# A change to a kernel

A Trainium2 kernel in raw Bass. Each change is traced through the code before it is run; then its result is given, and at the end why.

## The inputs

From the reference program:

~~~python
D_MODEL = 1024
BATCH = 1
SEQ = 1024
DEPTH = 1
SB_HEADS = 8
SB_HEAD_DIM = D_MODEL // SB_HEADS
SB_WIDTH = SB_HEADS * SB_HEAD_DIM
SB_BLOCK = 128
HG_HEADS = 8
HG_KEY_DIM = 128
HG_VAL_DIM = D_MODEL // HG_HEADS
HG_KEY_WIDTH = HG_HEADS * HG_KEY_DIM
HG_VAL_WIDTH = HG_HEADS * HG_VAL_DIM
HG_CHUNK = 64
N_BRANCHES = 2
RMS_EPS = 1e-6
IN_WIDTHS = (SB_WIDTH, SB_WIDTH, SB_WIDTH, SB_WIDTH,
             HG_KEY_WIDTH, HG_KEY_WIDTH, HG_VAL_WIDTH, HG_VAL_WIDTH,
             N_BRANCHES * D_MODEL)
IN_WIDTH = sum(IN_WIDTHS)
kernel_name = "hybrid_stickbreak_hgrn2_gated"
_drawn_inputs = setup_inputs
def setup_inputs(seed: int = 0) -> dict:
    key = jax.random.key(seed)
    ks = jax.random.split(key, 11)
    f32 = jnp.float32
    x = jax.random.normal(ks[0], (BATCH, SEQ, D_MODEL), f32)
    norm_g = 1.0 + 0.02 * jax.random.normal(ks[1], (DEPTH, D_MODEL), f32)
    w_in = jax.random.normal(ks[2], (DEPTH, D_MODEL, IN_WIDTH), f32) * D_MODEL ** -0.5
    b_gate = 0.1 * jax.random.normal(ks[3], (DEPTH, N_BRANCHES * D_MODEL), f32)
    lb_logits = 0.5 * jax.random.normal(ks[4], (DEPTH + 1, HG_HEADS, HG_KEY_DIM), f32)
    hg_norm_g = 1.0 + 0.02 * jax.random.normal(ks[5], (DEPTH, HG_HEADS, HG_VAL_DIM), f32)
    w_sb_proj = jax.random.normal(ks[6], (DEPTH, SB_WIDTH, D_MODEL), f32) * SB_WIDTH ** -0.5
    w_hg_proj = jax.random.normal(ks[7], (DEPTH, HG_VAL_WIDTH, D_MODEL), f32) * HG_VAL_WIDTH ** -0.5
    w_out = jax.random.normal(ks[8], (DEPTH, D_MODEL, D_MODEL), f32) * D_MODEL ** -0.5
    final_norm_g = 1.0 + 0.02 * jax.random.normal(ks[9], (D_MODEL,), f32)
    return {"x": x, "norm_g": norm_g, "w_in": w_in, "b_gate": b_gate, "lb_logits": lb_logits,
            "hg_norm_g": hg_norm_g, "w_sb_proj": w_sb_proj, "w_hg_proj": w_hg_proj,
            "w_out": w_out, "final_norm_g": final_norm_g}
def setup_inputs(seed=0):
    import zlib
    import numpy as np
    out = dict(_drawn_inputs(seed))
    spreads = {}
    factors = {'norm_g': 4.786,
     'b_gate': 4.224,
     'lb_logits': 3.246,
     'hg_norm_g': 8.0,
     'final_norm_g': 2.849}
    for name, (base, spread) in spreads.items():
        noise = np.random.default_rng([zlib.crc32(name.encode()), seed]).standard_normal(out[name].shape)
        drawn = base * np.exp(spread * noise) if base else spread * noise
        out[name] = __import__('jax').numpy.asarray(drawn.astype(out[name].dtype))
    for name, factor in factors.items():
        out[name] = (out[name] * factor).astype(out[name].dtype)
    return out
~~~

## The kernel

This version passes the check below. Parts that the changes do not touch are left out, as marked.

~~~python
from contextlib import ExitStack
import concourse.bass as bass
from concourse import mybir
F32 = mybir.dt.float32
F32R = mybir.dt.float32r
BF16 = mybir.dt.bfloat16
I32 = mybir.dt.int32
ACT = mybir.ActivationFunctionType
ALU = mybir.AluOpType
P = 128
D = 1024
S = 1024
KT = D // P
NT = S // P
HEADS = 8
HALF = S // 2
SLOTS = 16
EPS = 1e-6
SB_SCALE = float(P) ** -0.5
LEVELS = 7
CONSTANTS = 9 + 2 * LEVELS
SBUF_BASE = 16512
SB_Q, SB_K, SB_V, SB_Z, HG_Q, HG_F, HG_I, HG_Z, GATES = range(9)
HEAD_PANELS = (SB_Q, SB_K, HG_Q, HG_F, SB_Z, HG_Z, SB_V, HG_I)
PANEL_SLOT = (0, 1, 0, 1, 0, 1, 2, 3)
GATE_STEP = HEADS
N_GATE_PANELS = 2 * D // P
N_HEAD_PANELS = HEADS * len(HEAD_PANELS)
SB_PANEL0 = N_HEAD_PANELS + N_GATE_PANELS
HG_PANEL0 = SB_PANEL0 + D // P
OUT_PANEL0 = HG_PANEL0 + D // P
TAIL_SLOT0 = 10 * SLOTS
HEAD_SPLITS = {0: 1, 2: 2, 4: 3, 6: 4, 8: 5, 10: 6, 11: 7, 12: 8}
GATE_SPLITS = {0: 1, 2: 2, 4: 3, 6: 4, 8: 5, 10: 6, 12: 7, 14: 8}
OUT_COLUMNS = (0, 2, 3, 1, 4, 5, 6, 7)
QK_SLOT = {0: 0, 1: 1, 2: 2, 3: 3, 5: 4, 7: 5, 9: 6, 11: 7}
TR_SLOT = {1: 0, 2: 1, 3: 2, 4: 3, 7: 4, 9: 5, 11: 6, 13: 7}
PV_SLOT = {2: 0, 3: 1, 4: 2, 5: 3, 8: 4, 10: 5, 12: 6, 14: 7}
def tr_group(j, part):
    return j if j < 4 else 4 + 2 * (j - 4) + part
def need(engine, semaphore, value):
    if isinstance(value, int) and value <= 0:
        return
    engine.wait_ge(semaphore, value)
def build(nc, x, norm_g, w_in, b_gate, lb_logits, hg_norm_g, w_sb, w_hg, w_out, final_g, out):
    ctx = ExitStack()
    with ctx:
        def sem(name):
            return ctx.enter_context(nc.semaphore(name))
        def place(name, offset, free, dt=F32):
            return nc.alloc_sbuf_tensor_at(name, [P] + list(free), dt, offset=SBUF_BASE + offset)
        KB = 1024
        hT_hi = place("hT_hi", 0, [KT, S], F32R)
        hT_lo = place("hT_lo", 32 * KB, [KT, S], F32R)
        ohg_hi = place("ohg_hi", 0, [KT, S], F32R)
        ohg_lo = place("ohg_lo", 32 * KB, [KT, S], F32R)
        wo_hi = place("wo_hi", 0, [4, KT, P], F32R)
        wo_lo = place("wo_lo", 16 * KB, [4, KT, P], F32R)
        x_again = place("x_again", 32 * KB, [NT, D])
# ... lines 60 to 62 left out
        WORK = 104 * KB
        SET = 36 * KB
        def in_sets(name, at, free):
            return [place(f"{name}{i}", WORK + i * SET + at * KB, free) for i in range(2)]
# ... lines 67 to 82 left out
        ident = place("ident", at, [P])
# ... lines 84 to 86 left out
        ng = place("ng", at, [KT])
        lb = place("lb", at + 32, [HEADS])
# ... lines 89 to 92 left out
        rstd = place("rstd", at + 224, [NT])
        lb_in = place("lb_in", at + 256, [2, HEADS])
        before = place("before", at + 320, [P], BF16)
        not_before = place("not_before", at + 576, [P], BF16)
        x_tok = place("x_tok", WORK, [NT, D])
        square_dump = place("square_dump", WORK + 32 * KB, [D])
        osb_hi = place("osb_hi", WORK, [KT, S], F32R)
        osb_lo = place("osb_lo", WORK + 32 * KB, [KT, S], F32R)
# ... lines 101 to 103 left out
        res = place("res", WORK + 64 * KB, [NT, D])
        gate_in = place("gate_in", WORK + 96 * KB, [2, HALF])
# ... lines 106 to 108 left out
        osb_d = nc.dram_tensor("osb_d", (HEADS, P, 2, S), F32, kind="Internal").ap()
        ohg_d = nc.dram_tensor("ohg_d", (HEADS, P, 2, S), F32, kind="Internal").ap()
        gate_d = nc.dram_tensor("gate_d", (N_GATE_PANELS, P, S), F32, kind="Internal").ap()
        banks = ctx.enter_context(nc.psum_tensor("banks", [P, 8, HALF], F32))
# ... lines 113 to 117 left out
        x_in = [sem(f"x_in{i}") for i in range(NT)]
        small_in = sem("small_in")
        const_made = sem("const_made")
        ss_done = sem("ss_done")
        rms_x = sem("rms_x")
        rstd_ready = sem("rstd_ready")
        xn_ready = sem("xn_ready")
        xT_done = sem("xT_done")
        hT_hi_ready = sem("hT_hi_ready")
        hT_ready = sem("hT_ready")
        lb_step = sem("lb_step")
        w_loaded = [sem("w_loaded0"), sem("w_loaded1")]
        w_hi_ready = sem("w_hi_ready")
        w_ready = sem("w_ready")
        proj_done = sem("proj_done")
# ... lines 133 to 147 left out
        sb_stored = sem("sb_stored")
# ... lines 149 to 163 left out
        hg_split = sem("hg_split")
        hg_stored = sem("hg_stored")
        gate_made = sem("gate_made")
        gate_stored = [sem("gate_stored0"), sem("gate_stored1")]
        osb_in = sem("osb_in")
        ohg_in = sem("ohg_in")
        gate_loaded = [sem("gate_loaded0"), sem("gate_loaded1")]
# ... lines 171 to 173 left out
        y_ready = sem("y_ready")
# ... lines 175 to 177 left out
        res_ready = sem("res_ready")
# ... lines 179 to 183 left out
        block = ctx.enter_context(nc.Block())
        def halfs(t, b):
            return t[:, b * HALF:(b + 1) * HALF]
        def out_weights(column):
            if column < 4:
                return w_hi[:, column, :, :], w_lo[:, column, :, :]
            return wo_hi[:, column - 4, :, :], wo_lo[:, column - 4, :, :]
        def by_rows(w):
            return w.rearrange("(k p) e -> p k e", p=P)
        @block.sync
        def _(sp):
            for i in range(NT):
                sp.dma_start(x_tok[:, i, :], x[0, i * P:(i + 1) * P, :]).then_inc(x_in[i], 16)
            def load_panel(n_before, parity, source, first):
                need(sp, w_ready, n_before)
                sp.dma_start(w_raw[:, parity, :, :], by_rows(source)[:, :, bass.ds(first, P)]).then_inc(w_loaded[parity], 16)
            def load_head(h):
                for p, group in enumerate(HEAD_PANELS):
                    load_panel(8 * h + p - 1, p % 2, w_in[0], group * D + h * P)
            load_head(0)
            load_head(1)
            with sp.Fori(0, 3) as i:
                load_head(2 * i + 2)
                load_head(2 * i + 3)
            for p in range(N_GATE_PANELS):
                load_panel(N_HEAD_PANELS + p - 1, p % 2, w_in[0], GATES * D + p * P)
            for first, source in ((SB_PANEL0, w_sb[0]), (HG_PANEL0, w_hg[0])):
                with sp.Fori(0, D // P // 2) as i:
                    for c in range(2):
                        load_panel(2 * i + (first + c - 1), c, source, (2 * i + c) * P)
            for e, column in enumerate(OUT_COLUMNS):
                load_panel(OUT_PANEL0 + e - 1, e % 2, w_out[0], column * P)
                if e == 3:
                    sp.wait_ge(proj_done, TAIL_SLOT0 + 4 * KT)
                    for i in range(NT):
                        sp.dma_start(x_again[:, i, :], x[0, i * P:(i + 1) * P, :]).then_inc(x_again_in, 16)
                    sp.wait_ge(gated, 4 * KT)
                    sp.dma_start(fg[:, :], final_g.rearrange("(a n) -> a n", a=1).broadcast_to([P, D])).then_inc(fg_in, 16)
            for i in range(NT):
                sp.wait_ge(normed, i + 1)
                sp.dma_start(out[0, i * P:(i + 1) * P, :], res[:, i, :]).then_inc(stored, 16)
            sp.wait_ge(stored, 16 * NT)
        @block.gpsimd
        def _(pool):
            nc.gpsimd.memset(ident[:, :], 0.0).then_inc(const_made, 1)
            nc.gpsimd.memset(mean_w[:, :], 1.0 / P).then_inc(const_made, 1)
            nc.gpsimd.memset(kappa[:, S:S + 1], 1.0).then_inc(const_made, 1)
            nc.gpsimd.memset(level_mask[:, :, :], 1.0).then_inc(const_made, 1)
            nc.gpsimd.memset(before[:, :], 1.0).then_inc(const_made, 1)
            nc.gpsimd.memset(not_before[:, :], 0.0).then_inc(const_made, 1)
            pool.wait_ge(const_made, 6)
            nc.gpsimd.affine_select(out=ident[:, :], in_=ident[:, :], compare_op=ALU.not_equal, fill=1.0,
                                    base=0, pattern=[[-1, P]], channel_multiplier=1).then_inc(const_made, 1)
            nc.gpsimd.affine_select(out=before[:, :], in_=before[:, :], compare_op=ALU.is_gt, fill=0.0,
                                    base=0, pattern=[[-1, P]], channel_multiplier=1).then_inc(const_made, 1)
            nc.gpsimd.affine_select(out=not_before[:, :], in_=not_before[:, :], compare_op=ALU.is_gt, fill=1.0,
                                    base=0, pattern=[[-1, P]], channel_multiplier=1).then_inc(const_made, 1)
            made = 9
            for level in range(LEVELS):
                size = 1 << level
                pairs = P // 2 // size
                view = level_mask[:, level, :].rearrange("p (i b) -> p i b", b=size)
                nc.gpsimd.affine_select(out=view, in_=view, compare_op=ALU.is_ge, fill=0.0, base=0,
                                        pattern=[[-2 * size, pairs], [0, size]], channel_multiplier=1).then_inc(const_made, 1)
                made += 1
                pool.wait_ge(const_made, made)
                nc.gpsimd.affine_select(out=view, in_=view, compare_op=ALU.is_gt, fill=0.0, base=size,
                                        pattern=[[2 * size, pairs], [0, size]], channel_multiplier=-1).then_inc(const_made, 1)
                made += 1
            pool.wait_ge(const_made, made)
            def split(n, parity, slot):
                pool.wait_ge(w_hi_ready, n + 1)
                nc.gpsimd.tensor_tensor(w_lo[:, slot, :, :], w_raw[:, parity, :, :],
                                        w_hi[:, slot, :, :].bitcast(F32), ALU.subtract).then_inc(w_ready, 1)
            def split_out(e):
                pool.wait_ge(w_hi_ready, OUT_PANEL0 + e + 1)
                hi, lo = out_weights(OUT_COLUMNS[e])
                nc.gpsimd.tensor_tensor(lo, w_raw[:, e % 2, :, :], hi.bitcast(F32), ALU.subtract).then_inc(w_ready, 1)
            def step(h, splits):
                for u in range(SLOTS):
                    if u in splits:
                        p = splits[u]
                        slot = PANEL_SLOT[p] if splits is HEAD_SPLITS and p < 8 else p % 2
                        split(8 * h + p, p % 2, slot)
            split(0, 0, 0)
            step(0, HEAD_SPLITS)
            step(1, HEAD_SPLITS)
            with pool.Fori(0, 3) as i:
                step(2 * i + 2, HEAD_SPLITS)
                step(2 * i + 3, HEAD_SPLITS)
            step(GATE_STEP, GATE_SPLITS)
            step(GATE_STEP + 1, GATE_SPLITS)
            with pool.Fori(0, 2 * KT // 2) as i:
                split(2 * i + (SB_PANEL0 + 1), 1, 1)
                split(2 * i + (SB_PANEL0 + 2), 0, 0)
            for e in range(1, KT):
                split_out(e)
        @block.scalar
        def _(act):
            with nc.allow_non_contiguous_dma(reason="gains and biases, one value to a partition"):
                for dst, src in ((ng[:, :], norm_g[0].rearrange("(k p) -> p k", p=P)),
                                 (bg[:, :], b_gate[0].rearrange("(k p) -> p k", p=P)),
                                 (hgn[:, :], hg_norm_g[0].rearrange("h p -> p h")),
                                 (lb_in[:, 0, :], lb_logits[0].rearrange("h p -> p h")),
                                 (lb_in[:, 1, :], lb_logits[1].rearrange("h p -> p h"))):
                    act.dma_start(dst, src).then_inc(small_in, 16)
            def split(parity, slot, loads_before):
                act.wait_ge(w_loaded[parity], 16 * loads_before + 16)
                nc.scalar.activation(w_hi[:, slot, :, :], w_raw[:, parity, :, :], ACT.Copy).then_inc(w_hi_ready, 1)
            for i in range(NT):
                act.wait_ge(x_in[i], 16)
                need(act, ss_done, i)
                nc.scalar.activation(square_dump[:, :], x_tok[:, i, :], ACT.Square,
                                     accum_out=rstd[:, i:i + 1]).then_inc(ss_done, 1)
            act.wait_ge(ss_done, NT)
            nc.scalar.activation(rstd[:, :], rstd[:, :], ACT.Sqrt, scale=1.0 / D, bias=EPS).then_inc(rms_x, 1)
            for g in range(SLOTS):
                b, k = g // KT, g % KT
                act.wait_ge(xT_done, g + 1)
                if g == 0:
                    act.wait_ge(small_in, 16 * 5)
                nc.scalar.activation(halfs(hT_hi[:, k, :], b), banks[:, g % 8, :], ACT.Copy,
                                     scale=ng[:, k:k + 1]).then_inc(hT_hi_ready, 1)
            act.wait_ge(lb_step, 1)
            nc.scalar.activation(lb[:, :], lb_in[:, 0, :], ACT.Sigmoid).then_inc(lb_step, 1)
            split(0, 0, 0)
            def evacuate(h, u, s):
                p, b = u // 2, u % 2
                act.wait_ge(proj_done, 16 * h + u + 1)
                if u == 0:
                    need(act, sb_split, 2 * (h - 1))
                group = HEAD_PANELS[p]
                if group in (SB_Q, SB_K):
                    nc.scalar.activation(halfs((qT if group == SB_Q else kT)[s], b), pj[b], ACT.Copy).then_inc(proj_free[b], 1)
                elif group == HG_F:
                    nc.scalar.activation(halfs(forget[s], b), pj[b], ACT.Sigmoid).then_inc(proj_free[b], 1)
                elif group in (SB_V, HG_I):
                    t = 2 * (u - 12)
                    nc.scalar.activation(vv[s][:, t:t + 2, :, :], pj[b].rearrange("p (t g e) -> p t g e", t=2, g=2),
                                         ACT.Copy).then_inc(proj_free[b], 1)
                else:
                    dst = {HG_Q: hq, SB_Z: zT, HG_Z: hzT}[group][s]
                    nc.scalar.activation(halfs(dst, b), pj[b], ACT.Sigmoid).then_inc(proj_sig, 1)
            def make_gate(r, u):
                p, b = u // 2, u % 2
                act.wait_ge(proj_done, 16 * (GATE_STEP + r) + u + 1)
                if r == 0 and u == 0:
                    act.wait_ge(sb_split, 2 * (HEADS - 1))
                need(act, gate_stored[b], 16 * (8 * r + p))
                nc.scalar.activation(gate_out[r][:, b, :], pj[b], ACT.Sigmoid,
                                     bias=bg[:, 8 * r + p:8 * r + p + 1]).then_inc(proj_free[b], 1)
                act.wait_ge(proj_free[b], 8 * (GATE_STEP + r) + p + 1)
                act.dma_start(halfs(gate_d[8 * r + p], b), gate_out[r][:, b, :]).then_inc(gate_stored[b], 16)
            def take_turned(a, j, part):
                g = tr_group(j, part)
                first = 4 * part
                n = min(4, j + 1 - first)
                act.wait_ge(wtr_done, 12 * a + g + 1)
                need(act, pv_done, 8 * a + j - 1)
                nc.scalar.activation(wT[:, j % 2, first:first + n, :], turned[:, 0:n * P], ACT.Copy).then_inc(wT_ready, 1)
# ... lines 344 to 348 left out
            def attend_hg(a, u, s):
                if u == 8:
                    act.wait_ge(ktr_done, a + 1)
                    for b in range(2):
                        nc.scalar.activation(halfs(forget[s], b), halfs(hb, b), ACT.Copy).then_inc(kt_ready, 1)
                if u == 11:
                    act.wait_ge(ho_done, a + 1)
                    for b in range(2):
                        nc.scalar.activation(halfs(scT, b), halfs(hb, b), ACT.Square).then_inc(sq_done, 1)
                if u == 12:
                    act.wait_ge(hn_done, a + 1)
                    for b in range(2):
                        nc.scalar.activation(halfs(scT, b), halfs(hb, b), ACT.Sqrt, bias=EPS).then_inc(rms_done, 1)
            def store(what, a, b):
                split_sem, stored_sem, parts, dram = {"sb": (sb_split, sb_stored, sb_parts, osb_d),
                                                      "hg": (hg_split, hg_stored, hg_parts, ohg_d)}[what]
                act.wait_ge(split_sem, 2 * a + b + 1)
                act.dma_start(dram[a][:, :, b * HALF:(b + 1) * HALF], parts[:, :, :].bitcast(F32)).then_inc(stored_sem, 16)
            def step(h, attend, s, stores_before=True):
                gates = isinstance(h, int) and h >= GATE_STEP
                splits = GATE_SPLITS if gates else HEAD_SPLITS
                for u in range(SLOTS):
                    if attend and u in TR_SLOT and TR_SLOT[u] >= 4:
                        take_turned(h - 1, TR_SLOT[u], 0)
                    if gates:
                        make_gate(h - GATE_STEP, u)
                    else:
                        evacuate(h, u, s)
                    if attend and u in TR_SLOT:
                        take_turned(h - 1, TR_SLOT[u], 1 if TR_SLOT[u] >= 4 else 0)
                    if u in splits:
                        p = splits[u]
                        split(p % 2, PANEL_SLOT[p] if p < 8 and not gates else p % 2, 4 * h + p // 2)
                    if attend and u in QK_SLOT:
                        sigmoids(h - 1, QK_SLOT[u])
                    if u == 0 and stores_before:
                        store("sb", h - 2, 1)
                    if attend:
                        attend_hg(h - 1, u, 1 - s)
                        if u == 7:
                            store("sb", h - 1, 0)
                        if u >= 14:
                            store("hg", h - 1, u - 14)
            step(0, False, 0, False)
            step(1, True, 1, False)
            with act.Fori(0, 3) as i:
                step(2 * i + 2, True, 0)
                step(2 * i + 3, True, 1)
            step(GATE_STEP, True, 0)
            store("sb", HEADS - 1, 1)
            act.wait_ge(sb_stored, 32 * HEADS)
            act.wait_ge(hg_split, 2 * HEADS)
            for e in range(HEADS):
                for part, dst in enumerate((osb_hi, osb_lo)):
                    act.dma_start(dst[:, e, :].bitcast(F32), osb_d[e][:, part, :]).then_inc(osb_in, 16)
            step(GATE_STEP + 1, False, 1, False)
            act.wait_ge(hg_stored, 32 * HEADS)
            for e in range(HEADS):
                for part, dst in enumerate((ohg_hi, ohg_lo)):
                    act.dma_start(dst[:, e, :].bitcast(F32), ohg_d[e][:, part, :]).then_inc(ohg_in, 16)
            for b in range(2):
                act.wait_ge(gate_stored[b], 16 * N_GATE_PANELS)
            for b in range(2):
                act.dma_start(gate_in[:, b, :], halfs(gate_d[0], b)).then_inc(gate_loaded[b], 16)
            def tail_panel(i, c, more):
                act.wait_ge(proj_done, 4 * i + (2 * c + TAIL_SLOT0))
                split(1 - c, 1 - c, i + (SB_PANEL0 // 2 + c))
                for b in range(2 if more else 0):
                    act.wait_ge(gated, 4 * i + (2 * c + b + 1))
                    act.dma_start(gate_in[:, b, :], gate_d[2 * i + (c + 1)][:, b * HALF:(b + 1) * HALF]).then_inc(gate_loaded[b], 16)
            with act.Fori(0, KT - 1) as i:
                tail_panel(i, 0, True)
                tail_panel(i, 1, True)
            tail_panel(KT - 1, 0, True)
            tail_panel(KT - 1, 1, False)
            for e in range(1, KT):
                if e == 3:
                    act.wait_ge(proj_done, TAIL_SLOT0 + 4 * KT)
                act.wait_ge(w_loaded[e % 2], 16 * ((OUT_PANEL0 + e) // 2) + 16)
                nc.scalar.activation(out_weights(OUT_COLUMNS[e])[0], w_raw[:, e % 2, :, :], ACT.Copy).then_inc(w_hi_ready, 1)
            for i in range(NT):
                act.wait_ge(res_ready, NT + i + 1)
                need(act, res_ss, i)
                nc.scalar.activation(last_dump[:, :], res[:, i, :], ACT.Square, accum_out=rstd[:, i:i + 1]).then_inc(res_ss, 1)
                act.wait_ge(res_ss, i + 1)
                nc.scalar.activation(rstd[:, i:i + 1], rstd[:, i:i + 1], ACT.Sqrt, scale=1.0 / D, bias=EPS).then_inc(res_rms, 1)
        @block.vector
        def _(dve):
            v = nc.vector
            dve.wait_ge(small_in, 16 * 5)
            v.tensor_tensor(lb_in[:, 0, :], lb_in[:, 0, :], lb_in[:, 1, :], ALU.subtract).then_inc(lb_step, 1)
            dve.wait_ge(rms_x, 1)
            v.reciprocal(rstd[:, :], rstd[:, :]).then_inc(rstd_ready, 1)
            dve.wait_ge(rstd_ready, 1)
            for i in range(NT):
                v.tensor_scalar(x_tok[:, i, :], x_tok[:, i, :], rstd[:, i:i + 1], None, ALU.mult).then_inc(xn_ready, 1)
            for g in range(SLOTS):
                b, k = g // KT, g % KT
                dve.wait_ge(hT_hi_ready, g + 1)
                v.scalar_tensor_tensor(out=halfs(hT_lo[:, k, :], b), in0=banks[:, g % 8, :], scalar=ng[:, k:k + 1],
                                       in1=halfs(hT_hi[:, k, :], b).bitcast(F32), op0=ALU.mult, op1=ALU.subtract).then_inc(hT_ready, 1)
            dve.wait_ge(lb_step, 2)
            v.tensor_scalar(one_m_lb[:, :], lb[:, :], -1.0, 1.0, ALU.mult, ALU.add).then_inc(lb_step, 1)
            dve.wait_ge(lb_step, 3)
            def evacuate(h, u, s):
                p, b = u // 2, u % 2
                group = HEAD_PANELS[p]
                if group in (HG_Q, SB_Z, HG_Z):
                    dve.wait_ge(proj_sig, 6 * h + {HG_Q: 0, SB_Z: 2, HG_Z: 4}[group] + b + 1)
                    dst = halfs({HG_Q: hq, SB_Z: zT, HG_Z: hzT}[group][s], b)
                    v.tensor_tensor(dst, pj[b], dst, ALU.mult).then_inc(proj_free[b], 1)
                elif group == HG_F:
                    dve.wait_ge(proj_free[b], 8 * h + p + 1)
                    f = halfs(forget[s], b)
                    v.tensor_scalar(f, f, one_m_lb[:, bass.ds(h, 1)], lb[:, bass.ds(h, 1)], ALU.mult, ALU.add).then_inc(forget_ready, 1)
                    dve.wait_ge(forget_ready, 2 * h + b + 1)
                    v.tensor_scalar(halfs(hk[s], b), f, -1.0, 1.0, ALU.mult, ALU.add).then_inc(hk_ready, 1)
            def weigh(a, j):
                n = (j + 1) * P
# ... lines 468 to 475 left out
            def finish_sb(a, b, s):
                dve.wait_ge(pv_done, 8 * a + 4 * b + 4)
                o = halfs(qT[s], b)
                v.tensor_tensor(o, attended, halfs(zT[s], b), ALU.mult).then_inc(sb_taken, 1)
                dve.wait_ge(sb_taken, 2 * a + b + 1)
                need(dve, sb_stored, 32 * a + 16 * b)
                v.tensor_copy(sb_parts[:, 0, :], o).then_inc(sb_hi, 1)
                dve.wait_ge(sb_hi, 2 * a + b + 1)
                v.tensor_tensor(sb_parts[:, 1, :], o, sb_parts[:, 0, :].bitcast(F32), ALU.subtract).then_inc(sb_split, 1)
# ... lines 485 to 493 left out
                def pairs_of(t):
                    return t[s][:, :].rearrange("p (c two b) -> p c two b", two=2, b=size)
# ... lines 496 to 504 left out
            def attend_hg(a, u, s):
# ... lines 506 to 538 left out
                if u == 12:
# ... lines 540 to 542 left out
                    dve.wait_ge(on_done, 2 * a + 2)
                    v.tensor_tensor(hq[s][:, :], hq[s][:, :], scT[:, :], ALU.mult).then_inc(hg_norm, 1)
                    dve.wait_ge(hg_norm, 3 * a + 2)
                    v.tensor_tensor(hq[s][:, :], hq[s][:, :], hzT[s][:, :], ALU.mult).then_inc(hg_norm, 1)
                    dve.wait_ge(hg_norm, 3 * a + 3)
                if u in (13, 14):
                    finish_hg(a, u - 13, s)
            def step(h, attend, s):
                for u in range(SLOTS):
                    if not (isinstance(h, int) and h >= GATE_STEP):
                        evacuate(h, u, s)
                    if attend:
                        if u in QK_SLOT:
                            weigh(h - 1, QK_SLOT[u])
                        attend_hg(h - 1, u, 1 - s)
                        if u == 6:
                            finish_sb(h - 1, 0, 1 - s)
                        if u == 15:
                            finish_sb(h - 1, 1, 1 - s)
            step(0, False, 0)
            step(1, True, 1)
            with dve.Fori(0, 3) as i:
                step(2 * i + 2, True, 0)
                step(2 * i + 3, True, 1)
            step(GATE_STEP, True, 0)
            for b in range(2):
                dve.wait_ge(gate_stored[b], 16 * N_GATE_PANELS)
            def gate_sb(t, b, load):
                dve.wait_ge(proj_done, 2 * t + (TAIL_SLOT0 + b + 1))
                dve.wait_ge(gate_loaded[b], 16 * t + 16)
                dst = y_sum[:, t, b * HALF:(b + 1) * HALF] if isinstance(t, int) else y_sum[:, bass.ds(t, 1), b * HALF:(b + 1) * HALF].rearrange("p a n -> p (a n)")
                v.tensor_tensor(dst, pj[b], gate_in[:, b, :], ALU.mult).then_inc(gated, 1)
            with dve.Fori(0, KT) as t:
                gate_sb(t, 0, None)
                gate_sb(t, 1, None)
            with dve.Fori(0, KT) as t:
                for b in range(2):
                    dve.wait_ge(proj_done, 2 * t + (TAIL_SLOT0 + 2 * KT + b + 1))
                    dve.wait_ge(gate_loaded[b], 16 * t + (16 * KT + 16))
                    v.tensor_tensor(gate_in[:, b, :], pj[b], gate_in[:, b, :], ALU.mult).then_inc(y_part, 1)
                    dve.wait_ge(y_part, 2 * t + (b + 1))
                    def part(y):
                        return y[:, bass.ds(t, 1), b * HALF:(b + 1) * HALF].rearrange("p a n -> p (a n)")
                    v.tensor_tensor(part(y_sum), part(y_sum), gate_in[:, b, :], ALU.add).then_inc(gated, 1)
                    dve.wait_ge(gated, 2 * t + (2 * KT + b + 1))
                    v.tensor_copy(part(y_hi), part(y_sum)).then_inc(y_hi_ready, 1)
                    dve.wait_ge(y_hi_ready, 2 * t + (b + 1))
                    v.tensor_tensor(part(y_lo), part(y_sum), part(y_hi).bitcast(F32), ALU.subtract).then_inc(y_ready, 1)
            dve.wait_ge(x_again_in, 16 * NT)
            dve.wait_ge(y_ready, 2 * KT)
            def last_norm(i):
                dve.wait_ge(res_rms, i + 1)
                v.reciprocal(rstd[:, i:i + 1], rstd[:, i:i + 1]).then_inc(res_rstd, 1)
                dve.wait_ge(res_rstd, i + 1)
                v.scalar_tensor_tensor(out=res[:, i, :], in0=res[:, i, :], scalar=rstd[:, i:i + 1], in1=fg[:, :],
                                       op0=ALU.mult, op1=ALU.mult).then_inc(normed, 1)
            dve.wait_ge(fg_in, 16)
            for g in range(2 * NT):
                c, i = g // NT, g % NT
                dve.wait_ge(out_done, g + 1)
                cols = slice(c * HALF, (c + 1) * HALF)
                v.tensor_tensor(res[:, i, cols], banks[:, g % 8, :], x_again[:, i, cols], ALU.add).then_inc(res_ready, 1)
                if g > NT:
                    last_norm(i - 1)
            last_norm(NT - 1)
        @block.tensor
        def _(pe):
            mm = nc.tensor.matmul
            pe.wait_ge(const_made, CONSTANTS)
            for g in range(SLOTS):
                b, k = g // KT, g % KT
                pe.wait_ge(xn_ready, 4 * b + 4)
                need(pe, hT_ready, g - 7)
                for i in range(4):
                    last = nc.tensor.transpose(banks[:, g % 8, i * P:(i + 1) * P], x_tok[:, 4 * b + i, k * P:(k + 1) * P], ident[:, :])
                last.then_inc(xT_done, 1)
            pe.wait_ge(hT_ready, SLOTS)
            def feature_major(b, slot, hi, lo):
                for k in range(KT):
                    for z, (w, t) in enumerate(((w_hi, hi), (w_hi, lo), (w_lo, hi))):
                        last = mm(pj[b], w[:, slot, k, :], halfs(t[:, k, :], b), start=k == 0 and z == 0, stop=k == KT - 1 and z == 2)
                return last
            def token_major(b, t):
                for i in range(2):
                    dst = pj[b][:, i * 2 * P:(i + 1) * 2 * P].rearrange("p (g e) -> p g e", g=2)
                    for k in range(KT):
                        for z, (hh, w) in enumerate(((hT_hi, w_hi), (hT_lo, w_hi), (hT_hi, w_lo))):
                            last = mm(dst, hh[:, k, (t + i) * P:(t + i + 1) * P], w[:, 2:4, k, :],
                                      start=k == 0 and z == 0, stop=k == KT - 1 and z == 2)
                return last
            def project(h, u, gates):
                p, b = u // 2, u % 2
                need(pe, proj_free[b], 8 * h + p)
                if u % 2 == 0:
                    pe.wait_ge(w_ready, 8 * h + p + (2 if u == 12 and not gates else 1))
                if u >= 12 and not gates:
                    last = token_major(b, 2 * (u - 12))
                else:
                    last = feature_major(b, p % 2, hT_hi, hT_lo)
                last.then_inc(proj_done, 1)
            def scores(a, j, s):
                if j > 0:
                    pe.wait_ge(sig_done, 8 * a + j)
                n = (j + 1) * P
                for at in range(0, n, HALF):
                    m = min(HALF, n - at)
                    last = mm(score[:, at:at + m], qT[s][:, j * P:(j + 1) * P], kT[s][:, at:at + m], start=True, stop=True)
                last.then_inc(qk_done, 1)
            def turn(a, j, part):
                g = tr_group(j, part)
                pe.wait_ge(w_done, 8 * a + j + 1)
                need(pe, wT_ready, 12 * a + g)
                n = (j + 1) * P
                for i in range(4 * part, min(4 * part + 4, j + 1)):
                    last = nc.tensor.transpose(turned[:, (i % 4) * P:(i % 4 + 1) * P], beta[:, S - n + i * P:S - n + (i + 1) * P], ident[:, :])
                last.then_inc(wtr_done, 1)
            def attend_sb(a, j, s):
                pe.wait_ge(wT_ready, 12 * a + tr_group(j, 1 if j >= 4 else 0) + 1)
                if j % 4 == 0:
                    need(pe, sb_taken, 2 * a + j // 4)
                for i in range(j + 1):
                    last = mm(attended[:, (j % 4) * P:(j % 4 + 1) * P], vv[s][:, i, 0, :], wT[:, j % 2, i, :], start=i == 0, stop=i == j)
                last.then_inc(pv_done, 1)
            def attend_hg(a, u, s):
                def tile(t, n):
                    return t[:, n * P:(n + 1) * P]
# ... lines 669 to 702 left out
                if u == 12:
                    pe.wait_ge(sq_done, 2 * a + 2)
                    pe.wait_ge(on_done, 2 * a + 2)
                    for b in range(2):
                        last = mm(halfs(hb, b), mean_w[:, :], halfs(scT, b), start=True, stop=True)
                    last.then_inc(hn_done, 1)
            def step(h, attend, s):
                gates = isinstance(h, int) and h >= GATE_STEP
                a, o = h - 1, 1 - s
                for u in range(SLOTS):
                    if attend and u in TR_SLOT and TR_SLOT[u] >= 4:
                        turn(a, TR_SLOT[u], 0)
                    project(h, u, gates)
                    if attend:
                        if u in TR_SLOT:
                            turn(a, TR_SLOT[u], 1 if TR_SLOT[u] >= 4 else 0)
                        if u in QK_SLOT:
                            scores(a, QK_SLOT[u], o)
                        if u in PV_SLOT:
                            attend_sb(a, PV_SLOT[u], o)
                        attend_hg(a, u, o)
            step(0, False, 0)
            step(1, True, 1)
            with pe.Fori(0, 3) as i:
                step(2 * i + 2, True, 0)
                step(2 * i + 3, True, 1)
            step(GATE_STEP, True, 0)
            step(GATE_STEP + 1, False, 1)
            def branch_panel(t, c, first, hi, lo):
                pe.wait_ge(w_ready, t + (SB_PANEL0 + first + 1))
                for b in range(2):
                    if not (isinstance(t, int) and t + first == 0):
                        pe.wait_ge(gated, 2 * t + (2 * first + b - 1))
                    else:
                        pe.wait_ge(proj_free[b], TAIL_SLOT0 // 2)
                    feature_major(b, c, hi, lo).then_inc(proj_done, 1)
            pe.wait_ge(osb_in, 16 * 2 * HEADS)
            branch_panel(0, 0, 0, osb_hi, osb_lo)
            branch_panel(1, 1, 0, osb_hi, osb_lo)
            with pe.Fori(0, KT // 2 - 1) as i:
                branch_panel(2 * i + 2, 0, 0, osb_hi, osb_lo)
                branch_panel(2 * i + 3, 1, 0, osb_hi, osb_lo)
            pe.wait_ge(ohg_in, 16 * 2 * HEADS)
            with pe.Fori(0, KT // 2) as i:
                branch_panel(2 * i, 0, KT, ohg_hi, ohg_lo)
                branch_panel(2 * i + 1, 1, KT, ohg_hi, ohg_lo)
            pe.wait_ge(y_ready, 2 * KT)
            for g in range(2 * NT):
                c, i = g // NT, g % NT
                if i == 0:
                    pe.wait_ge(w_ready, OUT_PANEL0 + 4 * (c + 1))
                need(pe, res_ready, g - 7)
                dst = banks[:, g % 8, :].rearrange("p (g e) -> p g e", g=4)
                for k in range(KT):
                    hi, lo = (w_hi, w_lo) if c == 0 else (wo_hi, wo_lo)
                    for z, (y, w) in enumerate(((y_hi, hi), (y_lo, hi), (y_hi, lo))):
                        last = mm(dst, y[:, k, i * P:(i + 1) * P], w[:, :, k, :], start=k == 0 and z == 0, stop=k == KT - 1 and z == 2)
                last.then_inc(out_done, 1)
_INS = ("x", "norm_g", "w_in", "b_gate", "lb_logits", "hg_norm_g", "w_sb_proj", "w_hg_proj", "w_out", "final_norm_g")
def kernel(**inputs):
    import numpy as np
# ... lines 764 to 767 left out
    args = [nc.dram_tensor(name, a.shape, mybir.dt.from_np(a.dtype), kind="ExternalInput").ap() for name, a in arrays.items()]
    out = nc.dram_tensor("out", (1, S, D), F32, kind="ExternalOutput").ap()
# ... lines 770 to 773 left out
~~~

## The check

Each version is built for the chip and then run in the instruction-level simulator with its race detector on. The run must end, and the outputs must be finite and agree with the reference within bounds. A version can fail by a data race, a semaphore race, a deadlock, NaN or inf, wrong values, a read of memory that it has not written, or a refusal by the build. The simulator fills memory that was never written with NaN and refuses most reads of bytes that still belong to an earlier tile. The race detector takes semaphore waits and drains, with what follows from them, as order. Queue order serves between TensorE's matmuls and transposes, except in the row-tile case below; on another engine it does not order a compute instruction's write after an earlier compute instruction's read, whatever the distance. It also counts as data races, when nothing orders them, two engines on one PSUM bank and 32-partition quadrant, reads included; two matmuls from different row tiles of one tiling mode into one bank and quadrant; and two Pool instructions in which different Q7 cores both read or both write the same 16 partitions, the cores being counted from each operand's start partition. A wait on an engine's compute instruction covers its earlier compute instructions. Most reads of SBUF or PSUM bytes last written under another tensor's name are refused, padding included.

## Change 1, to the kernel above

~~~diff
--- before.py
+++ after.py
@@ -32,6 +32,7 @@
 TAIL_SLOT0 = 10 * SLOTS
 HEAD_SPLITS = {0: 1, 2: 2, 4: 3, 6: 4, 8: 5, 10: 6, 11: 7, 12: 8}
 GATE_SPLITS = {0: 1, 2: 2, 4: 3, 6: 4, 8: 5, 10: 6, 12: 7, 14: 8}
+START_ORDER = (0, 2, 1, 3) + tuple(range(4, SLOTS))
 OUT_COLUMNS = (0, 2, 3, 1, 4, 5, 6, 7)
 QK_SLOT = {0: 0, 1: 1, 2: 2, 3: 3, 5: 4, 7: 5, 9: 6, 11: 7}
 TR_SLOT = {1: 0, 2: 1, 3: 2, 4: 3, 7: 4, 9: 5, 11: 6, 13: 7}
@@ -188,19 +189,29 @@
             if column < 4:
                 return w_hi[:, column, :, :], w_lo[:, column, :, :]
             return wo_hi[:, column - 4, :, :], wo_lo[:, column - 4, :, :]
+        def xT_bank(g):
+            return banks[:, g if g < KT else 2 + (g - KT) % 6, :]
+        def out_bank(g):
+            return banks[:, (g + 2) % 8, :]
         def by_rows(w):
             return w.rearrange("(k p) e -> p k e", p=P)
         @block.sync
         def _(sp):
-            for i in range(NT):
+            def load_x(i):
                 sp.dma_start(x_tok[:, i, :], x[0, i * P:(i + 1) * P, :]).then_inc(x_in[i], 16)
             def load_panel(n_before, parity, source, first):
                 need(sp, w_ready, n_before)
                 sp.dma_start(w_raw[:, parity, :, :], by_rows(source)[:, :, bass.ds(first, P)]).then_inc(w_loaded[parity], 16)
-            def load_head(h):
-                for p, group in enumerate(HEAD_PANELS):
+            def load_head(h, first=0):
+                for p, group in enumerate(HEAD_PANELS[first:], first):
                     load_panel(8 * h + p - 1, p % 2, w_in[0], group * D + h * P)
-            load_head(0)
+            for i in range(NT // 2):
+                load_x(i)
+            for p in range(2):
+                load_panel(0, p, w_in[0], HEAD_PANELS[p] * D)
+            for i in range(NT // 2, NT):
+                load_x(i)
+            load_head(0, 2)
             load_head(1)
             with sp.Fori(0, 3) as i:
                 load_head(2 * i + 2)
@@ -263,10 +274,11 @@
                 for u in range(SLOTS):
                     if u in splits:
                         p = splits[u]
-                        slot = PANEL_SLOT[p] if splits is HEAD_SPLITS and p < 8 else p % 2
+                        slot = PANEL_SLOT[p] if splits is not GATE_SPLITS and p < 8 else p % 2
                         split(8 * h + p, p % 2, slot)
             split(0, 0, 0)
-            step(0, HEAD_SPLITS)
+            split(1, 1, 1)
+            step(0, {u: p for u, p in HEAD_SPLITS.items() if p > 1})
             step(1, HEAD_SPLITS)
             with pool.Fori(0, 3) as i:
                 step(2 * i + 2, HEAD_SPLITS)
@@ -290,26 +302,30 @@
             def split(parity, slot, loads_before):
                 act.wait_ge(w_loaded[parity], 16 * loads_before + 16)
                 nc.scalar.activation(w_hi[:, slot, :, :], w_raw[:, parity, :, :], ACT.Copy).then_inc(w_hi_ready, 1)
-            for i in range(NT):
-                act.wait_ge(x_in[i], 16)
-                need(act, ss_done, i)
-                nc.scalar.activation(square_dump[:, :], x_tok[:, i, :], ACT.Square,
-                                     accum_out=rstd[:, i:i + 1]).then_inc(ss_done, 1)
-            act.wait_ge(ss_done, NT)
-            nc.scalar.activation(rstd[:, :], rstd[:, :], ACT.Sqrt, scale=1.0 / D, bias=EPS).then_inc(rms_x, 1)
-            for g in range(SLOTS):
-                b, k = g // KT, g % KT
-                act.wait_ge(xT_done, g + 1)
-                if g == 0:
-                    act.wait_ge(small_in, 16 * 5)
-                nc.scalar.activation(halfs(hT_hi[:, k, :], b), banks[:, g % 8, :], ACT.Copy,
-                                     scale=ng[:, k:k + 1]).then_inc(hT_hi_ready, 1)
-            act.wait_ge(lb_step, 1)
-            nc.scalar.activation(lb[:, :], lb_in[:, 0, :], ACT.Sigmoid).then_inc(lb_step, 1)
+            def norm_tiles(first, n):
+                for i in range(first, first + n):
+                    act.wait_ge(x_in[i], 16)
+                    need(act, ss_done, i)
+                    nc.scalar.activation(square_dump[:, :], x_tok[:, i, :], ACT.Square,
+                                         accum_out=rstd[:, i:i + 1]).then_inc(ss_done, 1)
+                    act.wait_ge(ss_done, i + 1)
+                    nc.scalar.activation(rstd[:, i:i + 1], rstd[:, i:i + 1], ACT.Sqrt, scale=1.0 / D, bias=EPS).then_inc(rms_x, 1)
+            def take_hT(half):
+                for k in range(KT):
+                    g = KT * half + k
+                    act.wait_ge(xT_done, g + 1)
+                    if g == 0:
+                        act.wait_ge(small_in, 16 * 5)
+                    nc.scalar.activation(halfs(hT_hi[:, k, :], half), xT_bank(g), ACT.Copy,
+                                         scale=ng[:, k:k + 1]).then_inc(hT_hi_ready, 1)
+            norm_tiles(0, 4)
             split(0, 0, 0)
-            def evacuate(h, u, s):
+            take_hT(0)
+            split(1, 1, 0)
+            norm_tiles(4, 2)
+            def evacuate(h, u, s, position):
                 p, b = u // 2, u % 2
-                act.wait_ge(proj_done, 16 * h + u + 1)
+                act.wait_ge(proj_done, 16 * h + position + 1)
                 if u == 0:
                     need(act, sb_split, 2 * (h - 1))
                 group = HEAD_PANELS[p]
@@ -373,7 +389,7 @@
                     if gates:
                         make_gate(h - GATE_STEP, u)
                     else:
-                        evacuate(h, u, s)
+                        evacuate(h, u, s, u)
                     if attend and u in TR_SLOT:
                         take_turned(h - 1, TR_SLOT[u], 1 if TR_SLOT[u] >= 4 else 0)
                     if u in splits:
@@ -389,34 +405,55 @@
                             store("sb", h - 1, 0)
                         if u >= 14:
                             store("hg", h - 1, u - 14)
-            step(0, False, 0, False)
+                    if gates and not attend:
+                        come_back(u)
+            def come_back(u):
+                if u == 2:
+                    store("sb", HEADS - 1, 1)
+                if u == 5:
+                    act.wait_ge(sb_stored, 32 * HEADS)
+                    act.wait_ge(hg_split, 2 * HEADS)
+                if 5 <= u < 5 + HEADS:
+                    for part, dst in enumerate((osb_hi, osb_lo)):
+                        act.dma_start(dst[:, u - 5, :].bitcast(F32), osb_d[u - 5][:, part, :]).then_inc(osb_in, 16)
+                if u == 13:
+                    act.wait_ge(hg_stored, 32 * HEADS)
+                    for b in range(2):
+                        act.dma_start(gate_in[:, b, :], halfs(gate_d[0], b)).then_inc(gate_loaded[b], 16)
+            for position, u in enumerate(START_ORDER):
+                evacuate(0, u, 0, position)
+                if position == 0:
+                    norm_tiles(6, 2)
+                if position == 1:
+                    take_hT(1)
+                    act.wait_ge(lb_step, 1)
+                    nc.scalar.activation(lb[:, :], lb_in[:, 0, :], ACT.Sigmoid).then_inc(lb_step, 1)
+                if u in HEAD_SPLITS and u > 0:
+                    p = HEAD_SPLITS[u]
+                    split(p % 2, PANEL_SLOT[p] if p < 8 else p % 2, p // 2)
             step(1, True, 1, False)
             with act.Fori(0, 3) as i:
                 step(2 * i + 2, True, 0)
                 step(2 * i + 3, True, 1)
             step(GATE_STEP, True, 0)
-            store("sb", HEADS - 1, 1)
-            act.wait_ge(sb_stored, 32 * HEADS)
-            act.wait_ge(hg_split, 2 * HEADS)
-            for e in range(HEADS):
-                for part, dst in enumerate((osb_hi, osb_lo)):
-                    act.dma_start(dst[:, e, :].bitcast(F32), osb_d[e][:, part, :]).then_inc(osb_in, 16)
             step(GATE_STEP + 1, False, 1, False)
-            act.wait_ge(hg_stored, 32 * HEADS)
-            for e in range(HEADS):
-                for part, dst in enumerate((ohg_hi, ohg_lo)):
-                    act.dma_start(dst[:, e, :].bitcast(F32), ohg_d[e][:, part, :]).then_inc(ohg_in, 16)
             for b in range(2):
                 act.wait_ge(gate_stored[b], 16 * N_GATE_PANELS)
-            for b in range(2):
-                act.dma_start(gate_in[:, b, :], halfs(gate_d[0], b)).then_inc(gate_loaded[b], 16)
             def tail_panel(i, c, more):
                 act.wait_ge(proj_done, 4 * i + (2 * c + TAIL_SLOT0))
                 split(1 - c, 1 - c, i + (SB_PANEL0 // 2 + c))
                 for b in range(2 if more else 0):
                     act.wait_ge(gated, 4 * i + (2 * c + b + 1))
                     act.dma_start(gate_in[:, b, :], gate_d[2 * i + (c + 1)][:, b * HALF:(b + 1) * HALF]).then_inc(gate_loaded[b], 16)
-            with act.Fori(0, KT - 1) as i:
+            def fetch_ohg(e):
+                for part, dst in enumerate((ohg_hi, ohg_lo)):
+                    act.dma_start(dst[:, bass.ds(e, 1), :].rearrange("p a n -> p (a n)").bitcast(F32),
+                                  ohg_d[e][:, part, :]).then_inc(ohg_in, 16)
+            with act.Fori(0, KT // 2) as i:
+                for c in range(2):
+                    fetch_ohg(2 * i + c)
+                    tail_panel(i, c, True)
+            with act.Fori(KT // 2, KT - 1) as i:
                 tail_panel(i, 0, True)
                 tail_panel(i, 1, True)
             tail_panel(KT - 1, 0, True)
@@ -437,16 +474,17 @@
             v = nc.vector
             dve.wait_ge(small_in, 16 * 5)
             v.tensor_tensor(lb_in[:, 0, :], lb_in[:, 0, :], lb_in[:, 1, :], ALU.subtract).then_inc(lb_step, 1)
-            dve.wait_ge(rms_x, 1)
-            v.reciprocal(rstd[:, :], rstd[:, :]).then_inc(rstd_ready, 1)
-            dve.wait_ge(rstd_ready, 1)
-            for i in range(NT):
-                v.tensor_scalar(x_tok[:, i, :], x_tok[:, i, :], rstd[:, i:i + 1], None, ALU.mult).then_inc(xn_ready, 1)
-            for g in range(SLOTS):
-                b, k = g // KT, g % KT
-                dve.wait_ge(hT_hi_ready, g + 1)
-                v.scalar_tensor_tensor(out=halfs(hT_lo[:, k, :], b), in0=banks[:, g % 8, :], scalar=ng[:, k:k + 1],
-                                       in1=halfs(hT_hi[:, k, :], b).bitcast(F32), op0=ALU.mult, op1=ALU.subtract).then_inc(hT_ready, 1)
+            for half in range(2):
+                for i in range(4 * half, 4 * half + 4):
+                    dve.wait_ge(rms_x, i + 1)
+                    v.reciprocal(rstd[:, i:i + 1], rstd[:, i:i + 1]).then_inc(rstd_ready, 1)
+                    dve.wait_ge(rstd_ready, i + 1)
+                    v.tensor_scalar(x_tok[:, i, :], x_tok[:, i, :], rstd[:, i:i + 1], None, ALU.mult).then_inc(xn_ready, 1)
+                for k in range(KT):
+                    g = KT * half + k
+                    dve.wait_ge(hT_hi_ready, g + 1)
+                    v.scalar_tensor_tensor(out=halfs(hT_lo[:, k, :], half), in0=xT_bank(g), scalar=ng[:, k:k + 1],
+                                           in1=halfs(hT_hi[:, k, :], half).bitcast(F32), op0=ALU.mult, op1=ALU.subtract).then_inc(hT_ready, 1)
             dve.wait_ge(lb_step, 2)
             v.tensor_scalar(one_m_lb[:, :], lb[:, :], -1.0, 1.0, ALU.mult, ALU.add).then_inc(lb_step, 1)
             dve.wait_ge(lb_step, 3)
@@ -559,7 +597,8 @@
                             finish_sb(h - 1, 0, 1 - s)
                         if u == 15:
                             finish_sb(h - 1, 1, 1 - s)
-            step(0, False, 0)
+            for u in START_ORDER:
+                evacuate(0, u, 0)
             step(1, True, 1)
             with dve.Fori(0, 3) as i:
                 step(2 * i + 2, True, 0)
@@ -601,7 +640,7 @@
                 c, i = g // NT, g % NT
                 dve.wait_ge(out_done, g + 1)
                 cols = slice(c * HALF, (c + 1) * HALF)
-                v.tensor_tensor(res[:, i, cols], banks[:, g % 8, :], x_again[:, i, cols], ALU.add).then_inc(res_ready, 1)
+                v.tensor_tensor(res[:, i, cols], out_bank(g), x_again[:, i, cols], ALU.add).then_inc(res_ready, 1)
                 if g > NT:
                     last_norm(i - 1)
             last_norm(NT - 1)
@@ -609,16 +648,19 @@
         def _(pe):
             mm = nc.tensor.matmul
             pe.wait_ge(const_made, CONSTANTS)
-            for g in range(SLOTS):
-                b, k = g // KT, g % KT
-                pe.wait_ge(xn_ready, 4 * b + 4)
-                need(pe, hT_ready, g - 7)
-                for i in range(4):
-                    last = nc.tensor.transpose(banks[:, g % 8, i * P:(i + 1) * P], x_tok[:, 4 * b + i, k * P:(k + 1) * P], ident[:, :])
-                last.then_inc(xT_done, 1)
-            pe.wait_ge(hT_ready, SLOTS)
-            def feature_major(b, slot, hi, lo):
+            def turn_x(tile, k):
+                return nc.tensor.transpose(xT_bank(KT * (tile // 4) + k)[:, tile % 4 * P:(tile % 4 + 1) * P],
+                                           x_tok[:, tile, k * P:(k + 1) * P], ident[:, :])
+            for i in range(4):
+                pe.wait_ge(xn_ready, i + 1)
                 for k in range(KT):
+                    last = turn_x(i, k)
+                    if i == 3:
+                        last.then_inc(xT_done, 1)
+            def feature_major(b, slot, hi, lo, ready_from=None):
+                for k in range(KT):
+                    if ready_from is not None:
+                        pe.wait_ge(hT_ready, ready_from + k + 1)
                     for z, (w, t) in enumerate(((w_hi, hi), (w_hi, lo), (w_lo, hi))):
                         last = mm(pj[b], w[:, slot, k, :], halfs(t[:, k, :], b), start=k == 0 and z == 0, stop=k == KT - 1 and z == 2)
                 return last
@@ -630,7 +672,7 @@
                             last = mm(dst, hh[:, k, (t + i) * P:(t + i + 1) * P], w[:, 2:4, k, :],
                                       start=k == 0 and z == 0, stop=k == KT - 1 and z == 2)
                 return last
-            def project(h, u, gates):
+            def project(h, u, gates, ready_from=None):
                 p, b = u // 2, u % 2
                 need(pe, proj_free[b], 8 * h + p)
                 if u % 2 == 0:
@@ -638,7 +680,7 @@
                 if u >= 12 and not gates:
                     last = token_major(b, 2 * (u - 12))
                 else:
-                    last = feature_major(b, p % 2, hT_hi, hT_lo)
+                    last = feature_major(b, p % 2, hT_hi, hT_lo, ready_from)
                 last.then_inc(proj_done, 1)
             def scores(a, j, s):
                 if j > 0:
@@ -721,7 +763,15 @@
                         if u in PV_SLOT:
                             attend_sb(a, PV_SLOT[u], o)
                         attend_hg(a, u, o)
-            step(0, False, 0)
+            for u in START_ORDER:
+                if u == 1:
+                    for k in range(KT):
+                        pe.wait_ge(xn_ready, NT)
+                        pe.wait_ge(hT_ready, KT if k < 6 else KT + k - 5)
+                        for i in range(4, NT):
+                            last = turn_x(i, k)
+                        last.then_inc(xT_done, 1)
+                project(0, u, False, u * KT if u < 2 else None)
             step(1, True, 1)
             with pe.Fori(0, 3) as i:
                 step(2 * i + 2, True, 0)
@@ -746,14 +796,17 @@
             with pe.Fori(0, KT // 2) as i:
                 branch_panel(2 * i, 0, KT, ohg_hi, ohg_lo)
                 branch_panel(2 * i + 1, 1, KT, ohg_hi, ohg_lo)
-            pe.wait_ge(y_ready, 2 * KT)
             for g in range(2 * NT):
                 c, i = g // NT, g % NT
                 if i == 0:
                     pe.wait_ge(w_ready, OUT_PANEL0 + 4 * (c + 1))
                 need(pe, res_ready, g - 7)
-                dst = banks[:, g % 8, :].rearrange("p (g e) -> p g e", g=4)
+                if g == 0:
+                    pe.wait_ge(y_ready, 2 * KT - 2)
+                dst = out_bank(g).rearrange("p (g e) -> p g e", g=4)
                 for k in range(KT):
+                    if k == KT - 1 and g in (0, NT // 2):
+                        pe.wait_ge(y_ready, 2 * KT - 1 + g // (NT // 2))
                     hi, lo = (w_hi, w_lo) if c == 0 else (wo_hi, wo_lo)
                     for z, (y, w) in enumerate(((y_hi, hi), (y_lo, hi), (y_hi, lo))):
                         last = mm(dst, y[:, k, i * P:(i + 1) * P], w[:, :, k, :], start=k == 0 and z == 0, stop=k == KT - 1 and z == 2)
~~~

### Trace

1. The hunks in order.
 - `START_ORDER = (0, 2, 1, 3, 4, ...)`: the slot order for head 0.
 - `xT_bank`, `out_bank`: bank indices for the turned x and for the output groups.
 - SP: x tiles 0-3, panels 0 and 1, x tiles 4-7, then `load_head(0, 2)`.
 - Pool: `split(1, 1, 1)` hoisted; head 0 uses a dict without p = 1.
 - ACT opening: `norm_tiles`, `take_hT`; `rms_x` now counts to 8; `evacuate` gets `position`.
 - ACT `step`, `come_back`, and the head-0 loop over `START_ORDER` with its splits; ohg fetched inside the tail loop.
 - DVE: `rstd`, `x_tok` and `hT_lo` per half; head 0 in `START_ORDER`; `out_bank`.
 - PE: `turn_x`, `ready_from`, head 0 in `START_ORDER` with the second half's transposes before u = 1; finer `y_ready` waits.

2. Loads. Panels 0 and 1 go to `w_raw` parities 0 and 1 with n_before 0, so `need` returns. Panel 2 waits `w_ready` >= 1, which is Pool's `split(0, 0, 0)`, the last reader of parity 0 (ACT's copy came before it through `w_hi_ready`). `w_loaded[0]` reaches 16 then 32. The order is sound.

3. Opening counts. `norm_tiles(0, 4)` makes `rms_x` 1..4, with `ss_done` i+1 awaited before each in-place Sqrt. DVE waits `rms_x` i+1, then `rstd_ready` i+1, then raises `xn_ready`. PE transposes tile i after `xn_ready` >= i+1, and only i = 3 raises `xT_done`, to 8 in all. Each transpose writes its own 128 columns of bank k. This closes on TensorE completion in program order, which the Trainium skill states in "TensorE: Matmul & The Clock Gate".

4. Does head 0, u = 0 start too early on its bank? `project(0, 0, False, 0)` waits `w_ready` >= 1, then `hT_ready` >= k+1 before each k. ACT and DVE have both read bank k by then. The definition of `pj` lies in left-out lines; if it is banks 0 and 1, as `xT_bank` avoiding them for the second half suggests, `hT_ready` >= 1 frees bank 0.

5. Second-half banks. Groups 8..15 use banks 2,3,4,5,6,7,2,3. PE waits `hT_ready` >= 8 for k < 6, 9 for k = 6 (group 14 reuses group 8's bank 2), and 10 for k = 7 (group 15 reuses group 9's bank 3). The counts fit.

6. Is there a cycle? ACT: split of panel 0, `take_hT(0)`, split of panel 1, norms 4 and 5, evacuate u = 0 (`proj_done` >= 1), norms 6 and 7, evacuate u = 2 (`proj_done` >= 2). PE: u = 0; u = 2 (needs `proj_free[0]` >= 1 and `w_ready` >= 2); then transposes after `xn_ready` >= 8; then u = 1. Every need is met by something earlier, so there is no deadlock here.

7. x_tok against set 0. Positions 0 and 1 write half 0 of `qT[0]` and `kT[0]` while x tiles 4-7 are live at WORK+16..32 KB. The offsets of `qT` and `kT` are in left-out lines, so this is not judged.

8. Does moving u = 1 behind u = 2 disturb the weight slots? Panel 0 serves u = 0 and u = 1: `feature_major(b, p % 2, ...)` with p = 0 reads `w_hi` and `w_lo` slot 0. On ACT, position 1 has u = 2:
 `evacuate(0, 2, 0, 1)` waits `proj_done` >= 2, which counts u = 0 and u = 2 only.
 Then `take_hT(1)` waits `xT_done` 9..16, then the lb sigmoid follows a wait on `lb_step` >= 1.
 Then `if u in HEAD_SPLITS and u > 0` holds: HEAD_SPLITS[2] = 2, so `split(0, PANEL_SLOT[2], 1)` runs with PANEL_SLOT[2] = 0 and writes all of `w_hi[:, 0, :, :]`.

9. Could any wait place that write after u = 1? The split waits `w_loaded[0]` >= 32, meaning panel 2 has arrived, itself gated only by `w_ready` >= 1. `xT_done` 16 is raised by the last transpose, and u = 1's matmuls follow those transposes on PE. `lb_step` 1 is DVE's first instruction. None depends on `proj_done` 3. In the old order, `evacuate(0, 2)` waited `proj_done` >= 3, which covered u = 0, 1 and 2; that cover is gone.

10. How does it fall in time? u = 1 waits `hT_ready` 9..16, raised by DVE only after ACT's `hT_hi_ready` of the same group. The k = 7 matmuls therefore wait for DVE's work on group 15, while ACT goes from group 15's copy through one small sigmoid to the overwrite of slot 0. PE reads `w_hi[:, 0, k, :]` for u = 1 with no order to that write. Panel 2 values (HG_Q) can also reach u = 1's sums. Pool then does `split(2, 0, 0)`: its u = 2 entry waits only `w_hi_ready` >= 3 and writes `w_lo` slot 0, unordered with the same matmuls.

11. The next split: u = 1 is not in HEAD_SPLITS, and u = 3 is not either. u = 4 gives p = 3 into slot 1 after `proj_done` >= 5, which covers u = 3's reads of slot 1. Only panel 2's split is misplaced.

12. `come_back`: the osb loads at u = 5 wait `sb_stored` 256 and `hg_split` 16; gate_in loads at u = 13 follow `hg_stored` 256, and `gate_d[0]` was stored before `make_gate`'s waits of 16*14. `fetch_ohg` writes the hT space after `gate_stored` 256 on both parities, hence after the last gate projection; PE waits `ohg_in` 256.

13. The end. Group 0 writes bank 2 after `y_ready` >= 14, with 15 before its k = 7. Group 4 waits 16 before its k = 7. Groups 6 and 7 reach banks 0 and 1 after that, so the last `pj` reads are done.

14. Weighing: the fault met first is in head 0, where ACT's write of `w_hi` slot 0 for panel 2 has no order with PE's reads for u = 1, on any schedule, with Pool's write of `w_lo` slot 0 as a second instance. Wrong values would follow, but the unordered accesses are met first. The forecast is a data race.

Verdict before the run: it fails with a data race (chance of passing: 4 in 100).

### Result

The version failed with a data race.

~~~text
RaceCondition: Single-core race (core 0)
WRITE(w_hi_57) without proper synchronization with prior op READ(w_hi_57) which is PE instruction #114, but this WRITE is only synchronized with PE instructions through #112.
Prior Instruction I-3330 :  PE Matmult out=[dt.float32@banks_set+512:[[4096, 128], [1, 512]]] in=[dt.float32r@hT_lo_50_set+512:[[8192, 128], [1, 512]], dt.float32r@w_hi_57_set:[[4096, 128], [1, 128]]] start_tensor_calc=False stop_tensor_calc=False tile_size=(128, 128) tile_position=(0, 0) 
Current Instruction I-725 : ACT Activation wait:S[w_loaded0]>=32 out=[dt.float32r@w_hi_57_set:[[4096, 128], [1, 1024]]] in=[dt.float32@w_raw_56_set:[[2048, 128], [1, 1024]], 0, 1, 0] func=ActivationFunctionType.Copy  update:S[w_hi_ready]++1
~~~

## Trying a fix

Step 8 found this fault and step 9 the missing wait: I-725 is panel 2's copy into w_hi slot 0, ordered only through PE #112 while #114 still reads it. Keying the splits by position puts it behind evacuate(0, 1, 0, 2), whose proj_done >= 3 covers u = 1.

~~~diff
--- before.py
+++ after.py
@@ -429,6 +429,6 @@
                     act.wait_ge(lb_step, 1)
                     nc.scalar.activation(lb[:, :], lb_in[:, 0, :], ACT.Sigmoid).then_inc(lb_step, 1)
-                if u in HEAD_SPLITS and u > 0:
-                    p = HEAD_SPLITS[u]
+                if position in HEAD_SPLITS and position > 0:
+                    p = HEAD_SPLITS[position]
                     split(p % 2, PANEL_SLOT[p] if p < 8 else p % 2, p // 2)
             step(1, True, 1, False)
~~~

At position 2 ACT has waited proj_done >= 3, so slot 0 is free; Pool's w_lo write follows through w_hi_ready >= 3. Panel order and counts stay, and PE's u = 1 needs nothing from panel 2, so no cycle arises. What remains is hidden aliasing in left-out lines: x_tok against set 0, and gate_out[1] at u = 0 and 1 before come_back's waits. A pass is likelier than not. Chance of passing: 74 in 100.

The patched version passed the check.

The run confirms that the patch cures the fault, in the simulator only, since the patched version was not run on a chip. The split now waits for u = 1, so it gives up the overlap of panel 2's copy with those matmuls, which was the race itself. Pool's `w_lo` write needs no edit of its own. The forecast's worry over `x_tok` and `gate_out[1]` rested on left-out lines; the check reports no conflict there.

## Why change 1 failed

The rule is that a write needs an order after another engine's read. The check applies it, and the Trainium skill's "The Big Picture" page calls unsynced concurrent access a real hazard, so u = 1 could multiply by HG_Q weights on a chip (not run). Before the change, slot order and count agreed: `evacuate(0, 2)` stood before the split and its wait included u = 1.

The trace in hindsight. The forecast was right. Steps 8 and 9 decided it, and both hold. The second instance, in step 10, Pool's write of `w_lo` slot 0, was not named by the message. The patched version lacks it, since the third increment of `w_hi_ready` now follows `proj_done` >= 3. Steps 4 and 7 touched left-out lines: the `banks` +512 output agrees with step 4's supposition that `pj` is banks 0 and 1, and the passing run reports no conflict for step 7's `x_tok` doubt.

To carry over. When a loop's order is permuted and its wait counts become positions, check every action still keyed to the old index: a buffer overwrite needs an order, by its own wait or an explicit drain or by what follows from other waits and drains, after the last reader in the new order.
